# A change to a kernel

A Trainium2 kernel in Tile. Each change is traced through the code before it is run; then its result is given, and at the end why.

## The inputs

From the reference program:

~~~python
D_MODEL = 1024
BATCH = 1
SEQ = 1024
DEPTH = 1
HEAD_DIM = 64
ATTN_GROUPS = ((128, 1), (512, 4), (2048, 16))
N_GROUPS = len(ATTN_GROUPS)
ATTN_HEADS_PER_GROUP = 4
ATTN_GROUP_WIDTH = ATTN_HEADS_PER_GROUP * HEAD_DIM
Q_BLOCK = 128
ROPE_THETA = 10000.0
RWKV_HEADS = 8
RWKV_WIDTH = RWKV_HEADS * HEAD_DIM
DECAY_LORA = 32
ICLR_LORA = 32
GATE_LORA = 96
RWKV_GN_EPS = 64e-5
D_FF = 4 * D_MODEL
PLE_DIM = 256
NORM_EPS = 1e-6
ATTN_QKV_COLS = 3 * N_GROUPS * ATTN_GROUP_WIDTH
RWKV_SPLITS = (RWKV_WIDTH, 2 * RWKV_WIDTH, 3 * RWKV_WIDTH,
               3 * RWKV_WIDTH + DECAY_LORA, 3 * RWKV_WIDTH + DECAY_LORA + ICLR_LORA)
RWKV_COLS = 3 * RWKV_WIDTH + DECAY_LORA + ICLR_LORA + GATE_LORA
GATE_COLS = 2 * D_MODEL
IN_COLS = ATTN_QKV_COLS + RWKV_COLS + GATE_COLS
kernel_name = 'hybrid_dilated_attn_rwkv7_gated_block'
~~~

The reference program's inputs, by name, type and shape:

~~~text
x: float32 [1, 1024, 1024]
p: float32 [1, 1, 1024, 256]
mix_pre_norm: float32 [1, 1024]
w_in: float32 [1, 1024, 6048]
rwkv_mu: float32 [1, 1696]
rwkv_w0: float32 [1, 512]
rwkv_w2: float32 [1, 32, 512]
rwkv_a0: float32 [1, 512]
rwkv_a2: float32 [1, 32, 512]
rwkv_g2: float32 [1, 96, 512]
rwkv_k_k: float32 [1, 512]
rwkv_k_a: float32 [1, 512]
rwkv_r_k: float32 [1, 8, 64]
rwkv_ln_w: float32 [1, 512]
rwkv_ln_b: float32 [1, 512]
w_attn_up: float32 [1, 256, 1024]
w_rwkv_up: float32 [1, 512, 1024]
w_out: float32 [1, 1024, 1024]
mix_post_norm: float32 [1, 1024]
ffn_pre_norm: float32 [1, 1024]
w_ff_in: float32 [1, 1024, 4096]
w_ff_out: float32 [1, 4096, 1024]
ffn_post_norm: float32 [1, 1024]
w_ple: float32 [1, 256, 1024]
w_ple_gate: float32 [1, 1024, 1024]
ple_post_norm: float32 [1, 1024]
~~~

## The kernel

This version passes the check below. Parts that the changes do not touch are left out, as marked.

~~~python
import math
from contextlib import ExitStack
import numpy as np
import concourse.bass as bass
import concourse.tile as tile
from concourse import mybir
from concourse._compat import with_exitstack
F32 = mybir.dt.float32
F32R = mybir.dt.float32r
AF = mybir.ActivationFunctionType
OP = mybir.AluOpType
AX = mybir.AxisListType
PSUM = bass.MemoryType.PSUM
DRAM = bass.MemoryType.DRAM
D = 1024
T = 1024
KT = D // 128
HD = 64
DILS = (1, 4, 16)
CH = 64
NCH = T // CH
RW = 512
NU = RW // 128
FF = 4096
EPS = 1e-6
GN_EPS = 64e-5
DECAY = math.exp(-0.5)
SCALE = HD ** -0.5
NEG = -1e30
MM = 0.2267
ENTER, LEAVE, FULL = 0.3, 0.2, 0.2
HOP = 0.15
ISSUE, LAND, LAND_BIG = 0.6, 2.3, 3.6
LEAD, SPARE, LAG = 0.4, 0.5, 0.4
OTHERS = {mybir.EngineType.DVE, mybir.EngineType.Activation, mybir.EngineType.Pool, mybir.EngineType.SP}
TABLE = {AF.Exp: 0, AF.Sqrt: 1, AF.Sigmoid: 2, AF.Tanh: 2}
C_ID, C_MASK, C_BLK, C_RST, C_EPS, C_GN = 0, 128, 256, 384, 512, 513
N_CS0 = 514
C_BAND, C_BD, C_SEL = N_CS0, N_CS0 + 256, N_CS0 + 384
N_CST = C_SEL + 768
P_MUR, P_MUK, P_MUV, P_MUX, P_W0, P_A0, P_KK, P_KA, P_RK, P_LW, P_LB = (
    0, 4, 8, 12, 14, 18, 22, 26, 30, 34, 38)
N_PRM = 42
def place(x):
    if not hasattr(x, "ap"):
        x = x[:]
    row = math.prod(x.tensor.shape[1:])
    (_, n), *free = x.ap
    p, f = divmod(x.offset, row)
    return x.tensor.name, (p, p + n, f, f + 1 + sum((k - 1) * s for s, k in free))
class Written:
    def __init__(self):
        self.tiles = {}
    def put(self, x, t, eng):
        name, (a, b, c, d) = place(x)
        old = self.tiles.get(name, [])
        self.tiles[name] = [w for w in old if w[0] < a or w[1] > b or w[2] < c or w[3] > d]
        self.tiles[name].append((a, b, c, d, t, eng))
    def since(self, x, eng):
        name, (a, b, c, d) = place(x)
        return max((w[4] + (0.0 if w[5] is eng else HOP) for w in self.tiles.get(name, ())
                    if w[0] < b and a < w[1] and w[2] < d and c < w[3]), default=0.0)
class Engine:
    def __init__(self, eng, order, fixed, per, shared=False):
        self.eng, self.order, self.fixed, self.per, self.shared = eng, order, fixed, per, shared
        self.end, self.table = 0.0, None
        self.spare = None
# ... lines 68 to 93 left out
class Loads:
    def __init__(self, eng, order):
        self.eng, self.order = eng, order
        self.end = self.bus = 0.0
    def dma_start(self, out_, in_):
        o = self.order
        self.end = max(self.end, o.t, o.written.since(in_, self)) + ISSUE
        self.bus = max(self.bus, self.end + 1.2) + 4e-6 * math.prod(out_.shape) / 0.39
        land = max(self.end + (LAND if math.prod(out_.shape[1:]) < 1024 or out_.shape[0] < 128 else LAND_BIG),
                   self.bus + 0.9 if o.exact else 0.0)
        o.written.put(out_, land, self)
        self.eng.dma_start(out_, in_)
        return land
class Order:
    def __init__(self):
        self.t = self.dep = 0.0
        self.exact = False
        self.chains = []
        self.jobs = []
        self.dense = []
        self.cur = self.nxt = None
        self.busy = {}
        self.form = None
        self.written = Written()
    def turn(self, form):
        if form != self.form:
            if self.form not in (None, "full"):
                self.t += LEAVE
            if form:
                self.t += FULL if form == "full" else ENTER
            self.form = form
    def spawn(self, gen, prio=1, after=0.0):
        self.chains.append([self.t + after, prio, gen])
        self.chains.sort(key=lambda c: c[1])
    def add(self, body, load=None, gate=None, late=False):
        self.dense.append((gate, load, body, late))
    def soon(self, t, job):
        jobs = [job]
        def due():
            yield max(t - self.t, 0.0) + 0.2
            if jobs:
                jobs.pop()()
        self.jobs.append(jobs)
        self.spawn(due(), 0)
    def pick(self):
        for i, (gate, load, body, late) in enumerate(self.dense):
            if gate() if gate else i == 0:
                del self.dense[i]
                return body(*load()) if load else body(), late
        return None
    def ahead(self):
        if self.nxt is None:
            self.nxt = self.pick()
# ... lines 147 to 183 left out
    def until(self, t):
        return max(t - self.t, 0.0) + LAG
    def free(self, *tags):
        while any(self.busy.get(g, 0.0) > self.t for g in tags):
            yield max(min(self.busy.get(g, 0.0) for g in tags) - self.t, 0.05)
    def first(self, tags, n=0):
        tags = sorted(tags, key=lambda g: self.busy.get(g, 0.0))
        return tags[:n] if n else tags[0]
    def hold(self, tag):
        self.busy[tag] = self.dep + LAG
@with_exitstack
def layer(ctx: ExitStack, tc: tile.TileContext, x, pT, wz, wup, w_out, wff1, w_ff2, w_ple, w_pleg,
          lora, prm, gains, cst, rope, out):
    nc = tc.nc
    PE = nc.tensor
    sch = Order()
    SY = Loads(nc.sync, sch)
    V = Engine(nc.vector, sch, 0.18, 0.00104, True)
    S = Engine(nc.scalar, sch, 0.16, 0.00092)
    G = Engine(nc.gpsimd, sch, 0.15, 0.0022)
    ctx.enter_context(tc.manual_schedule(engines={mybir.EngineType.PE}))
    const = ctx.enter_context(tc.tile_pool(name="const", bufs=1))
    small = ctx.enter_context(tc.tile_pool(name="small", bufs=4))
    wpool = ctx.enter_context(tc.tile_pool(name="w", bufs=2))
    dram = ctx.enter_context(tc.tile_pool(name="dram", bufs=1, space=DRAM))
    rpad = ctx.enter_context(tc.tile_pool(name="rpad", bufs=1, side="right"))
    const.tile([128, 16], F32, name="lp")
    rpad.tile([128, 56], F32, name="rp")
    o_scr = [dram.tile([128, T], F32, name=f"oscr{w}") for w in range(NU)]
    g_scr = [dram.tile([128, T], F32, name=f"gscr{j}") for j in range(16)]
    h_scr = [dram.tile([128, D], F32, name=f"hscr{i}") for i in range(8)]
    sa_scr = [dram.tile([128, T], F32, name=f"sascr{w}") for w in range(2 * NU)]
    bv_scr = [dram.tile([128, T], F32, name=f"bvscr{w}") for w in range(NU)]
    og_scr = [dram.tile([128, T], F32, name=f"ogscr{w}") for w in range(NU)]
    pk = [dram.tile([128, n, 2, 1024], F32, name=f"pk{x}") for x, n in (("g", KT), ("e", 4), ("l", 2))]
    done = set()
    def mm(out_, a, b, us, start=True, stop=True):
        PE.matmul(out_, a, b, start=start, stop=stop)
        m = math.prod(a.shape[1:])
        sch.turn("full" if a.shape[0] > 64 and m > 64 else (a.shape[0], m))
        sch.t = max(sch.t, sch.written.since(a, None) - 0.1, sch.written.since(b, None) - 0.1) + us
        sch.written.put(out_, sch.t, None)
        sch.dep = sch.t
    def tr(out_, a, us, idn=None):
        PE.transpose(out_, a, ident if idn is None else idn)
        sch.turn("full" if a.shape[0] > 64 else a.shape[0])
        sch.t = max(sch.t, sch.written.since(a, None) - 0.1) + us
        sch.written.put(out_, sch.t, None)
        sch.dep = sch.t
    def mm3(ps, pairs):
        n = len(pairs)
        for i, (ah, al, bh, bl) in enumerate(pairs):
            PE.matmul(ps, ah, bh, start=i == 0, stop=False)
            yield MM
            PE.matmul(ps, ah, bl, start=False, stop=False)
            yield MM
            PE.matmul(ps, al, bh, start=False, stop=i == n - 1)
            yield MM
    def now(gen):
        for us in gen:
            sch.t += us
            sch.dep = sch.t
    def wait(cond):
        while not cond():
            yield 0.1
    def chain_bank(shape, name, tags=("m0", "m1")):
        tag = sch.first(tags)
        yield from sch.free(tag)
        return psum.tile(shape, F32, name=name, tag=tag), tag
    def wload(src, n=1024):
        raw = wpool.tile([128, 1024], F32, name="wr")
        land = SY.dma_start(raw[:, :n], src)
        hi = wpool.tile([128, 1024], F32R, name="wh")
        lo = wpool.tile([128, 1024], F32R, name="wl")
        def split():
            S.activation(hi[:, :n], raw[:, :n], AF.Copy)
            G.tensor_tensor(lo[:, :n], raw[:, :n], hi[:, :n], OP.subtract)
        if ("X", 0) in done:
            sch.soon(land, split)
# ... lines 263 to 265 left out
    def rstd_of(ss, name):
        r = small.tile([128, 1], F32, name=name)
        S.activation(r, ss, AF.Sqrt, bias=eps, scale=1.0 / D)
        V.reciprocal(r, r)
        return r
    psum = ctx.enter_context(tc.tile_pool(name="ps", bufs=1, space=PSUM))
    ust = ExitStack()
    upool = ust.enter_context(tc.tile_pool(name="u", bufs=1, side="right"))
    uT = [[upool.tile([128, KT, 512], F32R, name=f"u{p}{h}") for h in range(2)] for p in "hl"]
    zn = [0]
    def zbank():
        tags = ("z0", "z1", "s0")
        if ("X", 0) in done and ("P", NU - 1, 1) not in done:
            tags = tags[0:2]
        zn[0] += 1
        return psum.tile([128, 512], F32, name="z", tag=tags[zn[0] % len(tags)])
    def zhalf(ps, hi, lo, h):
        yield from mm3(ps, [(hi[:, k * 128:k * 128 + 128], lo[:, k * 128:k * 128 + 128],
                             uT[0][h][:, k, :], uT[1][h][:, k, :]) for k in range(KT)])
    edges = const.tile([128, 2], F32, name="edges")
    zl = [[], []]
    with tc.tile_pool(name="xin", bufs=1) as xp:
        xts = [xp.tile([128, D], F32, name=f"xt{i}") for i in range(8)]
        def load_x(*tiles):
            for i in tiles:
                SY.dma_start(xts[i], x[i * 128:(i + 1) * 128, :])
        first_turn = tc.manual_schedule(engines=OTHERS - {mybir.EngineType.SP})
        first_turn.__enter__()
        g1 = xp.tile([1, D], F32, name="g1")
        SY.dma_start(g1, gains[0:1, :])
        load_x(0, 1)
        cs = const.tile([128, N_CS0], F32, name="cs")
# ... lines 298 to 300 left out
        one = xp.tile([128, 128], F32, name="one")
        V.memset(one, 1.0)
        warm = xp.tile([1, 128], F32, name="warm")
        S.activation(warm, one[0:1], AF.Sqrt)
        def keep_warm(n):
            keep = zbank()[:, 0:128]
            for i in range(n):
                mm(keep, one, one, 0.107)
        keep_warm(4)
        g0 = xp.tile([128, D], F32, name="g0")
        for b, c in enumerate((slice(0, 512), slice(512, 1024))):
            ps = psum.tile([128, 512], F32, name="gb", tag=f"s{b + 2}")
# ... lines 313 to 317 left out
        def stats(i):
            ss = small.tile([128, 1], F32, name="ss")
            us = xp.tile([128, D], F32, name="us", bufs=4)
            S.activation(us, xts[i], AF.Square, accum_out=ss)
            ub[i] = us, rstd_of(ss, "rs")
        def scale(i):
            us, r = ub[i]
            V.scalar_tensor_tensor(us, xts[i], r, g0, op0=OP.mult, op1=OP.mult)
        def u_tile(i):
            h, ts = i // 4, slice((i % 4) * 128, (i % 4) * 128 + 128)
            us = ub[i][0]
            for b in range(2):
                ps = psum.tile([128, 4, 128], F32, name="tp", tag=("m0", "m1", "s1", "s2")[tp[0] % 4])
                tp[0] += 1
                for k in range(4):
                    tr(ps[:, k, :], us[:, (4 * b + k) * 128:(4 * b + k + 1) * 128], 0.11)
                o = (slice(None), slice(4 * b, 4 * b + 4), ts)
                S.activation(uT[0][h][o], ps, AF.Copy)
                V.tensor_tensor(uT[1][h][o], ps, uT[0][h][o], OP.subtract)
        def z_quarter(n, q):
            h, ts = q // 2, slice((q % 2) * 256, (q % 2) * 256 + 256)
            if q % 2 == 0:
                zl[h].append(psum.tile([128, 512], F32, name="z", tag="s3") if h and n else zbank())
            hi, lo = wl[n]
            now(mm3(zl[h][n][:, ts], [(hi[:, k * 128:k * 128 + 128], lo[:, k * 128:k * 128 + 128],
                                       uT[0][h][:, k, ts], uT[1][h][:, k, ts]) for k in range(KT)]))
# ... lines 344 to 365 left out
        pr = const.tile([128, N_PRM], F32, name="pr")
        SY.dma_start(pr, prm)
        omu = const.tile([128, 14], F32, name="omu")
        V.tensor_scalar(omu, pr[:, 0:14], -1.0, 1.0, op0=OP.mult, op1=OP.add)
        oka = const.tile([128, NU], F32, name="oka")
        V.tensor_scalar(oka, pr[:, P_KA:P_KA + NU], -1.0, 1.0, op0=OP.mult, op1=OP.add)
    rt = ctx.enter_context(tc.tile_pool(name="rt", bufs=1, reuse_waits="tile"))
    TAGN = {"BT": 2048, "TM0": 4096, "TM1": 4096, "AR0": 2048, "AR1": 2048, "BK": 2048, "BK2": 2048, "UV": 2048,
# ... lines 374 to 376 left out
    BUFS = {"gst": 2}
    def rtile(shape, name, tag, dt=F32):
        n = 1
        for d in shape[1:]:
            n *= d
        assert n <= TAGN[tag], (shape, tag)
        return rt.tile(shape, dt, name=name, tag=tag, bufs=BUFS.get(tag, 1))
    def shift_half(dst, ps, h, mu, om, edge, early=False):
        lo, hi = h * 512, h * 512 + 512
        S.activation(dst[:, lo:hi], ps, AF.Copy, scale=om)
# ... lines 387 to 395 left out
        S.activation(part, ps, AF.Copy, scale=mu)
# ... lines 397 to 401 left out
    def add_z(wi, evac, gate=None):
        def body(hi, lo):
            for h in range(2):
                ps = zbank()
                yield from zhalf(ps, hi, lo, h)
                evac(h, ps)
        sch.add(body, lambda: wload(wz[wi]), gate)
    def add_gate(j):
        def evac(h, ps):
            st = rtile([128, 512], "gst", "gst")
            S.activation(st, ps, AF.Copy)
            SY.dma_start(g_scr[j][:, h * 512:(h + 1) * 512], st)
        add_z(32 + j, evac, lambda: True)
# ... lines 415 to 478 left out
    RKV = {}
    def add_rkv(w):
        RKV[w] = {}
        for n, nm, pc in ((0, "r", P_MUR), (1, "k", P_MUK), (2, "v", P_MUV)):
            def evac(h, ps, nm=nm, pc=pc):
                d = RKV[w]
                if h == 0:
                    d["x" + nm] = rtile([128, T], nm, nm)
                    d["e" + nm] = small.tile([128, 1], F32, name="edge")
                shift_half(d["x" + nm], ps, h, pr[:, pc + w:pc + w + 1], omu[:, pc + w:pc + w + 1],
                           d["e" + nm])
                if h:
                    d[nm] = d["x" + nm]
# ... lines 492 to 495 left out
    hb = [blk[:, 64 * h:64 * h + 1] for h in range(2)]
    def head_sums(src, hs):
        ps, tag = yield from chain_bank([128, 512], "hs")
        mm(ps, blk, src[:, hs], 0.86)
        return ps, tag
    k2 = lambda t: t.rearrange("p (k c) -> p k c", k=2)
    halves = (slice(0, 512), slice(512, 1024))
    cen = const.tile([128, 128], F32, name="cen")
    V.scalar_tensor_tensor(cen, blk, -1.0 / HD, ident, op0=OP.mult, op1=OP.add)
    c3 = lambda t: t.rearrange("p (c t) -> p c t", c=NCH)
    U = {}
    XY = {}
    def elementwise(w):
        yield from wait(lambda: ("lo", 1, w) in done and (w == 0 or ("bv", w - 1) in done))
        pc = lambda c: pr[:, c + w:c + w + 1]
        En = rtile([128, T], "En", "En")
        Ep = rtile([128, T], "Ep", "Ep")
        a = rtile([128, T], "a", "a")
        SY.dma_start(En, sa_scr[2 * w])
        t0 = SY.dma_start(a, sa_scr[2 * w + 1])
        yield from wait(lambda: sch.t >= t0 and "r" in RKV[w] and "k" in RKV[w])
        r, k = RKV[w]["r"], RKV[w]["k"]
        BK = rtile([128, NCH, 128], "BK", ("BK", "BK2")[w % 2])
        kk = rtile([128, T], "kk", "kk")
        S.activation(kk, k, AF.Square, scale=pc(P_KK))
# ... lines 521 to 527 left out
        ps, tag = yield from chain_bank([128, 512], "hs")
        for i in range(8):
            mm(ps[:, 2 * i:2 * i + 2], kk[:, i * 128:(i + 1) * 128], cs[:, C_BLK:C_BLK + 128:64], 0.215)
        rn = small.tile([128, 16], F32, name="rn", bufs=1)
# ... lines 532 to 541 left out
        S.activation(En, Ep, AF.Exp, scale=DECAY)
        S.activation(Ep, Ep, AF.Exp, scale=-DECAY)
        d1 = sch.dep
        wc = small.tile([128, NCH], F32, name="wc", bufs=3)
# ... lines 546 to 548 left out
        AR = rtile([128, 2, NCH, 64], "AR", f"AR{w % 2}")
# ... lines 550 to 567 left out
        TM = rtile([128, NCH, 2, 2, 64], "TM", f"TM{w % 2}")
        yield sch.until(max(sch.dep, d2))
        for g in range(4):
# ... lines 571 to 575 left out
            pa = [psum.tile([128, 4, 128], F32, name="A", tag=t) for t in tags]
# ... lines 577 to 590 left out
    def bonus(w, r):
        yield from wait(lambda: "v" in RKV[w])
        v = RKV[w]["v"]
        for hs in halves:
            ps, tag = yield from head_sums(r, hs)
            V.tensor_tensor(r[:, hs], ps, v[:, hs], OP.mult)
            sch.hold(tag)
        SY.dma_start(bv_scr[w], r)
        done.add(("bv", w))
    def invert(w):
        TA = U[w]["TM"][:, :, 0]
        Mp = rtile([64, 32, 32], "Mp", "MP")
        X = XY["t"][0:64].rearrange("q (t p) -> q t p", t=32)
# ... lines 604 to 611 left out
        def steps():
            for s in range(31):
                n = 31 - s
                pv = pt[:, 0:(s + 1) * n].rearrange("q (t p) -> q t p", t=n)
                V.tensor_tensor(pv, X[:, s:s + 1, 0:s + 1].to_broadcast([64, n, s + 1]),
                                Mp[:, s + 1:, s:s + 1].to_broadcast([64, n, s + 1]), OP.mult)
                V.tensor_tensor(X[:, s + 1:, 0:s + 1], X[:, s + 1:, 0:s + 1], pv, OP.add)
                yield s < 30
        V.spare = steps()
# ... lines 621 to 624 left out
        TN = U[w]["TN"] = rtile([64, 32, 64], "TN", "BT")
        TQ = rtile([64, 32, 32], "TQ", "MP")
# ... lines 627 to 653 left out
    def fold_v(w):
        yield from wait(lambda: ("E", w) in done and "v" in RKV[w])
        d = U[w]
        v, TM = RKV[w]["v"], d["TM"]
        UV = d["UV"] = rtile([128, NCH, 128], "UV", "UV")
# ... lines 659 to 666 left out
        for g in range(2):
# ... lines 668 to 674 left out
            sch.hold(tag)
        yield from wait(lambda: ("bv", w) in done and ("lo", 2, w) in done)
        done.add(("v", w))
    def fold(w):
# ... lines 679 to 730 left out
    def scan(w):
        d = U[w]
        AR, TM, wc = d["AR"], d["TM"], d["wc"]
        for c in range(1, NCH - 1):
            if c % 8 == 1:
                qb, tag = yield from chain_bank([128, 8, 64], "q", ("s0", "s1"))
            q = qb[:, (c - 1) % 8, :]
            mm(q, TM[:, c, 0].rearrange("p h k -> p (h k)"), AR[:, 0, c - 1], 0.113)
            V.scalar_tensor_tensor(AR[:, 0, c], q, wc[:, c:c + 1], AR[:, 0, c], op0=OP.mult, op1=OP.add)
            sch.hold(tag)
            yield None
    def read_out(w):
        d = U[w]
        AR, TM, UV = d["AR"], d["TM"], d["UV"]
# ... lines 745 to 761 left out
    def post(w, b, ps, tag):
        pc = lambda c: pr[:, c + w:c + w + 1]
        ts = halves[b]
# ... lines 765 to 767 left out
        ps = ps.rearrange("p c t -> p (c t)")
# ... lines 769 to 779 left out
        ps, tag = yield from chain_bank([128, 512], "hv")
        for i in range(4):
            mm(ps[:, 2 * i:2 * i + 2], sq[:, i * 128:(i + 1) * 128], cs[:, C_BLK:C_BLK + 128:64], 0.215)
        vc = small.tile([128, 8], F32, name="vc", bufs=2)
# ... lines 784 to 789 left out
        ps, tag = yield from chain_bank([128, 512], "yt")
        for i in range(4):
            tr(ps[:, i * 128:(i + 1) * 128], rb[:, i * 128:(i + 1) * 128], 0.11)
        V.scalar_tensor_tensor(yc, yc, pc(P_LW), ps, op0=OP.mult, op1=OP.mult)
        sch.hold(tag)
        V.tensor_tensor(yc, yc, bv, OP.add)
        V.scalar_tensor_tensor(og, yc, pc(P_LB), og, op0=OP.add, op1=OP.mult)
        stored[0] = SY.dma_start(o_scr[w][:, ts], og)
        done.add(("P", w, b))
    def prepare():
        for w in range(NU):
            yield from wait(lambda: w < 2 or ("F", w - 2) in done)
            yield from elementwise(w)
    def inverses():
        yield from wait(lambda: ("lo", 2, NU - 1) in done)
        XY["t"] = rtile([128, T], "xy", "px")
        for w in range(NU):
            yield from wait(lambda: ("E", w) in done)
            yield from invert(w)
    def rwkv():
        for w in range(NU):
            yield from fold_v(w)
            yield from wait(lambda: ("T", w) in done)
            yield from fold(w)
            yield from scan(w)
            yield from read_out(w)
    GORD = (2, 1, 0)
    A = {}
    rope_t, MD, NAT = {}, {}, {}
    def attn_ok(n, x):
        if n < 2:
            return (("S", NU - 2) in done and ("E", NU - 1) in done and ("bv", NU - 1) in done
                    and (x < 2 or n == 0 or ("vk", 0) in done and ("v", NU - 1) in done))
        return (("Q", n - 2) if x < 2 else ("vk", n - 1)) in done
    def add_attn(n):
# ... lines 825 to 827 left out
        L = T // d
        base = 14 + (g * 2 + hp) * 3
        A[n] = {}
        def permuted(dst, ps, h):
            S.activation(dst.rearrange("p (r i) -> p i r", r=d)[:, h * (L // 2):(h + 1) * (L // 2), :],
                         ps.rearrange("p (i r) -> p i r", r=d), AF.Copy)
        def turned(z, sw):
            G.tensor_tensor(sw, sw, rope_t[g][:, 1], OP.mult)
            V.tensor_tensor(z, z, rope_t[g][:, 0], OP.mult)
            yield max(G.end - sch.t, 0.0) + 1.0
            V.tensor_tensor(z, z, sw, OP.add)
            A[n].setdefault("qk", []).append(V.end + 0.5)
# ... lines 840 to 854 left out
        def v_evac(h, ps):
            if h == 0:
                A[n]["vx"] = rtile([128, T], "v", "v" if n else "TM0")
            permuted(A[n]["vx"], ps, h)
            if h == 1:
                A[n][2] = A[n]["vx"]
                A[n]["t"] = sch.dep
# ... lines 862 to 864 left out
    def attention():
        yield from wait(lambda: ("P", NU - 1, 1) in done)
        in_turn.__exit__(None, None, None)
        V.shared = False
# ... lines 869 to 871 left out
        def stat(n=4):
            c = col[0]
            col[0] += 8 * n
            return st[:, c:c + 8 * n].rearrange("p (a b) -> p a b", b=n)
        SB = rtile([128, 4, 2, 256], "SB", "BK")
        PB = rtile([128, 4, 4, 128], "PB", "UV")
        vkb = rtile([128, 2, 8, 128], "vkb", "BT")
        def turn(n):
            yield from wait(lambda: 2 in A[n])
            yield sch.until(A[n]["t"])
            for b in range(2):
                ps, tag = yield from chain_bank([128, 4, 128], "av", ("s1", "s2"))
                for i in range(4):
                    tr(ps[:, i, :], A[n][2][:, (4 * b + i) * 128:(4 * b + i + 1) * 128], 0.107)
                S.activation(vkb[:, n % 2, 4 * b:4 * b + 4, :], ps, AF.Copy)
                sch.hold(tag)
            done.add(("vk", n))
        def at_last(n):
            yield from turn(n)
            if n == 5:
                sraw.append(rtile([128, 768], "sraw", "v"))
                SY.dma_start(sraw[0], cst[:, C_SEL:C_SEL + 768])
        def nat(g):
            NAT[g] = yield from natural(g, stat)
# ... lines 896 to 898 left out
        OTA = rtile([128, 2, 2, T], "OTA", "TM0")
        OTB = rtile([128, 2, 2, T], "OTB", "TM1")
        OT = {g: (OTA[:, 0], OTA[:, 1], OTB[:, 0])[i] for i, g in enumerate(GORD)}
# ... lines 902 to 904 left out
        B = {}
        po = None
        def scores(r):
# ... lines 908 to 912 left out
            sps = [psum.tile([128, 2, 256], F32, name="sc", tag=f"m{h}") for h in range(2)]
# ... lines 914 to 920 left out
            for b in blocks(r):
# ... lines 922 to 929 left out
                nm = small.tile([128, 2], F32, name="nm")
# ... lines 931 to 938 left out
        def turns(r):
            for b in blocks(r):
                nk = B[r, b][0] // 128
                tp = psum.tile([128, 4, 128], F32, name="pt", tag=f"s{1 + b % 2}")
# ... lines 943 to 945 left out
                P = PB[:, b % 4]
# ... lines 947 to 981 left out
        def asked(r):
            return r < 24 and len(A[r // 4].get("qk", ())) == 2 and sch.t >= max(A[r // 4]["qk"]) + LAG
        while o < 24:
            yield from wait(lambda: (asked(s) or t < s or o < t) and (o == t or ("vk", o // 4) in done))
            yield from sch.free("m0", "m1", "s1", "s2", "s3")
            sch.dep = sch.t
            at = s, t, o
            if at[2] < at[1]:
                if o % 2 == 0:
                    po = psum.tile([128, 4, 128], F32, name="po", tag="s3")
# ... lines 992 to 1001 left out
        load_or(3, V)
        yield from wait(lambda: len(NAT) == 3)
        sel = rtile([128, 6, 128], "sel", "px", F32R)
        V.tensor_copy(sel.rearrange("p a b -> p (a b)"), sraw[0])
        yield from combine(OT, OTB[:, 1], stat, sel)
    def natural(g, stat):
        src = MD[g]
# ... lines 1009 to 1021 left out
        ps, tag = yield from chain_bank([128, 64], "rc")
# ... lines 1023 to 1031 left out
        M, den, t2 = stat(), stat(), stat()
# ... lines 1033 to 1098 left out
    def mgpool():
        if not mg_:
            ust.close()
            mg_["p"] = ctx.enter_context(tc.tile_pool(name="mg", bufs=1, side="right", reuse_waits="tile"))
        return mg_["p"]
    def mtile(p, h, shape, name, dt):
        return mgpool().tile(shape, dt, name=name, tag=f"mt{p}{h}")
# ... lines 1106 to 1108 left out
    def bank(tags=("s1", "s2", "s3")):
        zi[0] += 1
        return psum.tile([128, 512], F32, name="bk", tag=tags[zi[0] % len(tags)])
    def load_or(w, eng):
        raw = wpool.tile([128, 1024], F32, name="wr")
        land = SY.dma_start(raw, o_scr[w])
        hl = rtile([128, 2, T], "orw", ("AR0", "AR1", "BK", "UV")[w], F32R)
        def split():
            S.activation(hl[:, 0], raw, AF.Copy)
            eng.tensor_tensor(hl[:, 1], raw, hl[:, 0], OP.subtract)
        sch.soon(land, split)
        orT[w] = (hl[:, 0], hl[:, 1])
# ... lines 1121 to 1130 left out
            def gates():
                for g in gt:
                    S.activation(g, g, AF.Sigmoid)
# ... lines 1134 to 1149 left out
                        mT[p][h] = mtile("hl"[p], h, [128, KT, 512], f"mt{p}{h}", F32R)
# ... lines 1151 to 1160 left out
    GA, GB = ("TM0", "TM1"), ("AR0", "AR1", "BK", "UV")
    def pieces(tags, name, dt):
        out_ = []
        for tag in tags:
            n = TAGN[tag] // 1024
            t = rtile([128, n, 1024], name, tag, dt)
            out_ += [t[:, i] for i in range(n)]
        return out_
    class Split:
        def __init__(self, pcs):
            self.p = [k2(t) for t in pcs]
        def __getitem__(self, key):
            _, k, t = key
            return self.p[k // 2][:, k % 2, t]
    def wsplit(raw_src, outs, shape=None, eng=G, eng2=V):
        raw = wpool.tile([128, 1024], F32, name="wr")
        raw = k2(raw) if shape else raw
        SY.dma_start(raw, raw_src)
        for i, (hi, lo, sl) in enumerate(outs):
            S.activation(hi, raw if sl is None else raw[:, sl], AF.Copy)
            (eng2 if i else eng).tensor_tensor(lo, raw if sl is None else raw[:, sl], hi, OP.subtract)
    def wo_half(c, tags):
        pcs = pieces(tags, f"wo{c}", F32R)
        res = []
        for i in range(4):
            hi, lo = k2(pcs[i]), k2(pcs[4 + i])
            wsplit(w_out[256 * i:256 * i + 256, halves[c]].rearrange("(k p) c -> p k c", p=128),
                   [(hi, lo, None)], 2, G if c else V)
            res += [(hi[:, k, :], lo[:, k, :]) for k in range(2)]
        return res
    def tok(i):
        return i // 4, slice((i % 4) * 128, (i % 4) * 128 + 128)
    wo = {}
    y0 = {}
    ss0 = const.tile([128, 8], F32, name="ss0")
# ... lines 1196 to 1229 left out
    def ss2(srcs, jks):
        sc = small.tile([128, 2], F32, name="sc")
        for c in range(2):
            S.activation(jks[c], srcs[c], AF.Square, accum_out=sc[:, c:c + 1])
        ss = small.tile([128, 1], F32, name="ss")
        V.tensor_tensor(ss, sc[:, 0:1], sc[:, 1:2], OP.add)
        return rstd_of(ss, "rs")
    def put_T(srcs, hi, lo, i):
        ts = slice(i * 128, i * 128 + 128)
        for b in range(2):
            ps, tag = yield from chain_bank([128, 4, 128], "tp")
            for k in range(4):
                tr(ps[:, k, :], srcs[b][:, k * 128:(k + 1) * 128], 0.107)
            if isinstance(hi, Split):
                for q in range(2):
                    o = 2 * b + q
                    S.activation(hi.p[o][:, :, ts], ps[:, 2 * q:2 * q + 2, :], AF.Copy)
                    V.tensor_tensor(lo.p[o][:, :, ts], ps[:, 2 * q:2 * q + 2, :], hi.p[o][:, :, ts],
                                    OP.subtract)
            else:
                o = (slice(None), slice(4 * b, 4 * b + 4), ts)
                S.activation(hi[o], ps, AF.Copy)
                V.tensor_tensor(lo[o], ps, hi[o], OP.subtract)
            sch.hold(tag)
    def mixed(i, ps):
        h = i // 4
        yield from wait(lambda: i == 0 or ("M", i - 1) in done and (i < 2 or i - 2 in t_f))
        if i == 4:
            for p in range(2):
                fT[p][1] = mtile("hl"[p], 0, [128, KT, 512], f"f1{p}", F32R)
        xt = gn["x"][i % 2]
        hh = [gn["h"][:, i % 2, c] for c in range(2)]
        ss = small.tile([128, 1], F32, name="ss")
        S.activation(rtile([128, 512], "jk", "gst"), ps, AF.Square, accum_out=ss)
        V.tensor_tensor(hh[1], ps, gn["m"][:, halves[1]], OP.mult)
        V.tensor_tensor(ss, ss, ss0[:, i:i + 1], OP.add)
        r = rstd_of(ss, "rs")
        for c, y in ((0, y0[i // 2][:, i % 2]), (1, hh[1])):
            V.scalar_tensor_tensor(hh[c], y, r, xt[:, halves[c]], op0=OP.mult, op1=OP.add)
            SY.dma_start(h_scr[i][:, halves[c]], hh[c])
        r = ss2(hh, [xt[:, halves[0]], xt[:, halves[1]]])
        for c in range(2):
            V.scalar_tensor_tensor(hh[c], hh[c], r, gn["f"][:, halves[c]], op0=OP.mult, op1=OP.mult)
        done.add(("M", i))
        yield sch.until(sch.dep + 0.3)
        yield from put_T(hh, fT[0][h], fT[1][h], i % 4)
        t_f[i] = sch.dep + 0.1
    NP = FF // 256
    MUL = (3, 6, 5, 2, 4, 1, 7)
    LEFT = {1: (0, 3, OP.add), 2: (1, 3, OP.add), 3: (0,), 4: (3,), 5: (0, 2, OP.add), 6: (1, 0, OP.subtract),
            7: (2, 3, OP.subtract)}
    RIGHT = {1: (0, 3, OP.add), 2: (0,), 3: (1, 3, OP.subtract), 4: (2, 0, OP.subtract), 5: (3,),
             6: (0, 1, OP.add), 7: (2, 3, OP.add)}
    QUARTER = ((7, 5), (4, 6))
    tot = {}
    raw_h, raw_w, duo = {}, {}, {}
    last = {}
    def totals():
        for p, (x, y) in enumerate(QUARTER):
            t = mtile("hl"[p], 1, [128, 2, 4, 512], f"tot{p}", F32)
            tot[x], tot[y] = t[:, 0], t[:, 1]
        for x, tag in ((1, "BT"), (2, "AR0"), (3, "AR1")):
            tot[x] = rtile([128, 4, 512], "tot", tag)
    def acc(i, c):
        return tot[QUARTER[i // 4][c]][:, i % 4]
    SHARE = {1: ((7, OP.add), (6, OP.add)), 2: ((4, OP.add), (6, OP.subtract)), 3: ((5, OP.add), (6, OP.add)),
             4: ((4, OP.add), (7, OP.add)), 5: ((5, OP.add), (7, OP.subtract)), 6: ((6, OP.add),),
             7: ((7, OP.add),)}
    SINCE = {5: 10, 3: 11, 4: 12, 2: 13, 1: 14}
    folds = []
    def collect(p, i):
        for x, y, t, op in folds[:2]:
            G.tensor_tensor(tot[x][:, t], tot[x][:, t], tot[y][:, t], op)
        del folds[:2]
        if SINCE.get(i) == p + 1:
            folds.extend((x, i, t, op) for t in range(4) for x, op in SHARE[i] if x != i)
    def ff1_half(ps, hi, lo, h):
        return mm3(ps, [(hi[:, k * 128:(k + 1) * 128], lo[:, k * 128:(k + 1) * 128],
                         fT[0][h][:, k, slice(0, 512)], fT[1][h][:, k, slice(0, 512)]) for k in range(KT)])
    def ff1_evac(ps, j, h):
        p, x = j // 2, 2 * (j % 2) + h
        if p not in raw_h:
            raw_h[p] = rtile([128, 4, 512], "hr", ("BK", "UV")[p % 2])
        f1 = rtile([128, 512], "f1", "gst")
        S.activation(f1, ps, AF.Relu)
        S.activation(raw_h[p][:, x], f1, AF.Square)
        if x == 3 and p == NP - 1:
            last_split(1, (1,), ())
    def last_split(k, hs, ws):
        if k not in last:
            if k == 0:
                last["h"] = rtile([128, 4, 512], "lh", "BK", F32R)
                last["w"] = [rtile([128, 1024], "lw", t, F32R) for t in ("r", "k")]
            last[k] = (rtile([128, 2, 512], "lhl", ("Ep", "En")[k], F32R),
                       rtile([128, 1024], "lwl", ("kk", "MP")[k], F32R))
        for h in hs:
            x = 2 * k + h
            S.activation(last["h"][:, x], raw_h[NP - 1][:, x], AF.Copy)
            V.tensor_tensor(last[k][0][:, h], raw_h[NP - 1][:, x], last["h"][:, x], OP.subtract)
        for _ in ws:
            SY.dma_start(last["w"][k].bitcast(F32), pk[2][:, k, 0])
            SY.dma_start(last[k][1].bitcast(F32), pk[2][:, k, 1])
    def load_w2(p):
        if p == NP - 1:
            return
        if p % 2 == 0:
            raw_w[p] = [rtile([128, 1024], "w2r", t) for t in ("r", "k")]
        else:
            t = rtile([128, 2, 1024], "w2r", "BK2")
            raw_w[p] = [t[:, 0], t[:, 1]]
        for k in range(2):
            SY.dma_start(raw_w[p][k], w_ff2[(2 * p + k) * 128:(2 * p + k + 1) * 128, :])
    def split2(src, tag, spare, eng):
        if len(src) == 3:
            t = rtile([128, 512], "sum", spare)
            G.tensor_tensor(t, *src)
        else:
            t = src[0]
        d = rtile([128, 2, 512], "duo", tag, F32R)
        S.activation(d[:, 0], t, AF.Copy)
        eng.tensor_tensor(d[:, 1], t, d[:, 0], OP.subtract)
        return d
    def prep(n):
        p, i = n // 7, MUL[n % 7]
        if p >= NP - 1:
            return
        hq = [raw_h[p][:, x] for x in range(4)]
        wq = [raw_w[p][x // 2][:, halves[x % 2]] for x in range(4)]
        pick = lambda q, spec: [q[x] for x in spec[:2]] + list(spec[2:])
        duo[n] = (split2(pick(hq, LEFT[i]), ("Ep", "En", "a")[n % 3], ("ex", "py")[n % 2], V),
                  split2(pick(wq, RIGHT[i]), ("kk", "MP", "px")[n % 3], "pg", G))
    def product(n):
        p, i = n // 7, MUL[n % 7]
        prep(n + 2)
        a, b = duo.pop(n)
        if not tot:
            totals()
        for t in range(4):
            ts = slice(t * 128, t * 128 + 128)
            ps = bank(("s1", "s2", "s3", "m0", "m1"))
            yield from mm3(ps, [(a[:, 0, ts], a[:, 1, ts], b[:, 0], b[:, 1])])
            if p == 0:
                V.tensor_copy(tot[i][:, t], ps)
                continue
            for x, op in SHARE[i] if p >= SINCE.get(i, NP) else ((i, OP.add),):
                V.tensor_tensor(tot[x][:, t], tot[x][:, t], ps, op)
        collect(p, i)
    gp = {}
    row = lambda w, k: w[k * 128:(k + 1) * 128, :]
    GP = ([(pk[1], k, row(w_ple, k)) for k in range(2)]
          + [(pk[1], 2 + h, pT[:, halves[h]].rearrange("(k p) c -> p k c", p=128)) for h in range(2)]
          + [(pk[2], k, row(w_ff2, FF // 128 - 2 + k)) for k in range(2)]
          + [(pk[0], k, row(w_pleg, k)) for k in range(KT)])
    def part(n):
        u, x = n // 3 - 3, n % 3
        if not 0 <= u < 2 * len(GP) or x == 1:
            return
        dst, k, src = GP[u // 2]
        c = halves[u % 2]
        if x == 0:
            gp["t"] = rtile([128, 2, 512], "gp", "v", F32R)
            SY.dma_start(gp["t"][:, 0].bitcast(F32), src[:, c] if len(src.shape) == 2 else src[:, u % 2])
            return
        raw, hi = gp["t"][:, 0].bitcast(F32), gp["t"][:, 1]
        lo = rtile([128, 512], "gpl", "yc", F32R)
        S.activation(hi, raw, AF.Copy)
        V.tensor_tensor(lo, raw, hi, OP.subtract)
        SY.dma_start(dst[:, k, 0, c], hi.bitcast(F32))
        SY.dma_start(dst[:, k, 1, c], lo.bitcast(F32))
    def ff1(j):
        def body(hi, lo):
            p = j // 2
            if j == 3:
                last["turn"] = tc.manual_schedule(engines={mybir.EngineType.SP})
                last["turn"].__enter__()
            muls = iter(range(7 * p - 7 + 4 * (j % 2), 7 * p - 7 + (7 if j % 2 else 4)))
            for h in range(0 if j > 2 else 1, 2):
                ps = zbank()
                g = ff1_half(ps, hi, lo, h)
                for k in range(2):
                    for _ in range(12):
                        yield next(g)
                    if k:
                        for _ in g:
                            pass
                        ff1_evac(ps, j, h)
                    for n in [x for _ in range(1 if j > 2 else 2) for x in (next(muls, None),) if x is not None]:
                        yield from product(n)
                        part(n)
# ... lines 1419 to 1427 left out
    def third():
        if "third" not in last:
            raw = rtile([128, 1024], "w3", "MP")
            land = SY.dma_start(raw, wff1[2])
            w = rtile([128, 2, 1024], "w3", "BK2", F32R)
            def split():
                S.activation(w[:, 0], raw, AF.Copy)
                G.tensor_tensor(w[:, 1], raw, w[:, 0], OP.subtract)
            sch.soon(land, split)
            last["third"] = (w[:, 0], w[:, 1])
        return last["third"]
# ... lines 1439 to 1452 left out
        def load():
            w = wload(wff1[0]), wload(wff1[1])
            third()
            return w
        sch.add(body, load, late=True)
# ... lines 1458 to 1479 left out
    P = {}
    def e_weights(n):
        t = rtile([128, 2, 1024], "pe", ("AR1", "AR0", "BT", "UV")[n], F32R)
        SY.dma_start(t.bitcast(F32), pk[1][:, n])
        if n < 2:
            for x, w in zip(P.setdefault("w", ([], [])), (t[:, 0], t[:, 1])):
                x.append(w)
        else:
            P[f"p{n - 2}"] = [k2(t[:, 0]), k2(t[:, 1])]
    def last_weights():
        pg = pieces(GA, "wpg", F32R)
        P["wpg"] = [[Split(pg[4 * p:4 * p + 4]), mtile("hl"[p], 0, [128, KT, 512], "wpg", F32R)]
                    for p in range(2)]
        P["g3"] = rtile([128, D], "g3", "v")
        SY.dma_start(P["g3"], gains[3:4, :].to_broadcast([128, D]))
        def chain():
            land = 0.0
            for c in range(2):
                for k in range(0, KT, 2):
                    for p in range(2):
                        w = P["wpg"][p][c]
                        yield max(SY.bus - 4.0 - sch.t, 0.0)
                        land = SY.dma_start((w.p[k // 2] if c == 0 else w[:, k:k + 2, :]).bitcast(F32),
                                            pk[0][:, k:k + 2, p, halves[c]])
                yield max(land - sch.t, 0.0)
                done.add(("wpg", c))
            e_weights(3)
        sch.spawn(chain(), 2)
    def ple_tiles():
        t = rtile([128, 2, D], "sg", "BK")
        P["sg"] = [rtile([128, D], "sg", t) for t in ("Ep", "En", "kk")] + [t[:, 0]]
        P["g4"] = rtile([128, D], "g4", "MP")
        SY.dma_start(P["g4"], gains[4:5, :].to_broadcast([128, D]))
    def e_operands(i, c):
        h, ts = tok(i)
        p = P[f"p{h}"]
        return [(p[0][:, k, ts], p[1][:, k, ts], P["w"][0][k][:, c], P["w"][1][k][:, c]) for k in range(2)]
    def e_ahead(i):
        def body():
            if i == 0:
                t = rtile([128, 2, D], "eg", "BK2")
                P["eg"] = [t[:, 0], t[:, 1]] + [rtile([128, D], "eg", t) for t in ("a", "px")]
            for c in halves:
                ps = bank()
                yield from mm3(ps, e_operands(i, c))
                S.activation(P["eg"][i][:, c], ps, AF.Copy)
        sch.add(body)
    E_LOADS = (7 * NP - 19, 7 * NP - 15, 7 * NP - 11)
    hT = {}
    hls = {}
    def hl_load(i):
        hl = [rtile([128, 512], "hl", (("ex", "py"), ("yc", "pg"))[i % 2][c]) for c in range(2)]
        hls[i] = hl, [SY.dma_start(hl[c], h_scr[i][:, halves[c]]) for c in range(2)][1]
    def finish(i):
        yield from wait(lambda: i == 0 or ("H", i - 1) in done)
        a = [acc(i, 0), acc(i, 1)]
        hl, land = hls[i]
        if i < 7:
            hl_load(i + 1)
        yield sch.until(land if i else sch.dep)
        r = ss2(a, [rtile([128, 512], "j", "gst") for c in range(2)])
        for c in range(2):
            V.scalar_tensor_tensor(a[c], a[c], r, P["g3"][:, halves[c]], op0=OP.mult, op1=OP.mult)
        for c in range(2):
            (G if c and i else V).tensor_tensor(a[c], a[c], hl[c], OP.add)
        done.add(("H", i))
        yield sch.until(sch.dep + 0.3)
        yield from wait(lambda: i == 0 or i - 1 in hT and (i < 2 or ("G", i - 2) in done))
        hi = wpool.tile([128, KT, 128], F32R, name="wh")
        lo = wpool.tile([128, KT, 128], F32R, name="wl")
        yield from put_T(a, hi, lo, 0)
        hT[i] = (hi, lo, sch.dep + 0.1)
    def gate_mm(i):
        def body():
# ... lines 1554 to 1557 left out
            for c in range(2):
                while ("wpg", c) not in done:
                    yield 0.0
                ps = zbank()
                yield from mm3(ps, [(hi[:, k, :], lo[:, k, :], wpg[0][c][:, k, slice(0, 512)],
                                     wpg[1][c][:, k, slice(0, 512)]) for k in range(KT)])
                S.activation(P["sg"][i % 4][:, halves[c]], ps, AF.Sigmoid)
            if i == 7:
                warm = small.tile([128, 1], F32, name="ss")
                S.activation(warm, P["sg"][i % 4][:, D - 1:D], AF.Sqrt)
            done.add(("G", i))
        sch.add(body, None, lambda: ("wpg", 0) in done and i in hT and sch.t >= hT[i][2])
    def e_mm(i):
        def body():
            sg, eg = P["sg"][i % 4], P["eg"][i % 4]
            cols = halves if i < 7 else (halves[0], slice(512, 768), slice(768, 1024))
            sc = small.tile([128, 4], F32, name="sc")
# ... lines 1575 to 1590 left out
            if i == 7:
                r = small.tile([128, 1], F32, name="rs")
# ... lines 1593 to 1625 left out
_INS = ["x", "pT", "wz", "wup", "w_out", "wff1", "w_ff2", "w_ple", "w_pleg", "lora", "prm", "gains",
        "cst", "rope"]
def _constants():
# ... lines 1629 to 1651 left out
    for g, d in enumerate(DILS):
        order = np.arange(T).reshape(T // d, d).T.reshape(-1)
        rope[g, 0] = np.tile(cos[:, order], (4, 1))
        rope[g, 1] = np.tile(np.concatenate([-sin[:, order], sin[:, order]]), (2, 1))
    return c, rope
def _tiles(w, cols):
    k, n = w.shape[0] // 128, w.shape[1] // 128
    return np.ascontiguousarray(w.reshape(k, 128, n, 128).transpose(2, 1, 0, 3).reshape(n, 128, k * 128))
def _layout(inp):
    g = {k: np.asarray(v) for k, v in inp.items()}
    w = g["w_in"][0]
    A, R = 3 * 768, 1696
# ... lines 1664 to 1703 left out
def kernel(**inputs):
# ... lines 1705 to 1710 left out
    for name in _INS:
        a = np.ascontiguousarray(lay[name])
        arrays[f"in_{name}_dram"] = a
        args.append(nc.dram_tensor(f"in_{name}_dram", a.shape, mybir.dt.from_np(a.dtype),
                                   kind="ExternalInput").ap())
    args.append(nc.dram_tensor("out_0_dram", (T, D), F32, kind="ExternalOutput").ap())
# ... lines 1717 to 1721 left out
~~~

## The check

Each version is built for the chip and then run in the instruction-level simulator with its race detector on. The run must end, and the outputs must be finite and agree with the reference within bounds. A version can fail by a data race, a semaphore race, a deadlock, NaN or inf, wrong values, a read of memory that it has not written, or a refusal by the build. The simulator fills memory that was never written with NaN and refuses most reads of bytes that still belong to an earlier tile. Tile gives a tile its slot at its first write; tiles of one tag take their slots in the order in which the code first writes them, while other ready work may be reordered; a deadlock over slots is found when the kernel is built.

## Change 1, to the kernel above

~~~diff
--- before.py
+++ after.py
@@ -230,14 +230,14 @@
         sch.t = max(sch.t, sch.written.since(a, None) - 0.1) + us
         sch.written.put(out_, sch.t, None)
         sch.dep = sch.t
-    def mm3(ps, pairs):
+    def mm3(ps, pairs, start=True):
         n = len(pairs)
         for i, (ah, al, bh, bl) in enumerate(pairs):
-            PE.matmul(ps, ah, bh, start=i == 0, stop=False)
+            PE.matmul(ps, ah, bh, start=start and i == 0, stop=False, skip_group_check=not start)
             yield MM
-            PE.matmul(ps, ah, bl, start=False, stop=False)
+            PE.matmul(ps, ah, bl, start=False, stop=False, skip_group_check=not start)
             yield MM
-            PE.matmul(ps, al, bh, start=False, stop=i == n - 1)
+            PE.matmul(ps, al, bh, start=False, stop=i == n - 1, skip_group_check=not start)
             yield MM
     def now(gen):
         for us in gen:
@@ -1275,34 +1275,17 @@
         yield from put_T(hh, fT[0][h], fT[1][h], i % 4)
         t_f[i] = sch.dep + 0.1
     NP = FF // 256
-    MUL = (3, 6, 5, 2, 4, 1, 7)
-    LEFT = {1: (0, 3, OP.add), 2: (1, 3, OP.add), 3: (0,), 4: (3,), 5: (0, 2, OP.add), 6: (1, 0, OP.subtract),
-            7: (2, 3, OP.subtract)}
-    RIGHT = {1: (0, 3, OP.add), 2: (0,), 3: (1, 3, OP.subtract), 4: (2, 0, OP.subtract), 5: (3,),
-             6: (0, 1, OP.add), 7: (2, 3, OP.add)}
-    QUARTER = ((7, 5), (4, 6))
-    tot = {}
+    MUL = (2, 1, 6, 5, 3, 7, 4)
+    INTO = {1: (0, 0), 6: (1, 0), 5: (1, 1), 3: (0, 1), 7: (1, 1), 4: (1, 0), 2: (0, 0)}
+    FIRST = (2, 1, 7)
+    tot = []
     raw_h, raw_w, duo = {}, {}, {}
     last = {}
     def totals():
-        for p, (x, y) in enumerate(QUARTER):
-            t = mtile("hl"[p], 1, [128, 2, 4, 512], f"tot{p}", F32)
-            tot[x], tot[y] = t[:, 0], t[:, 1]
-        for x, tag in ((1, "BT"), (2, "AR0"), (3, "AR1")):
-            tot[x] = rtile([128, 4, 512], "tot", tag)
+        for m in range(2):
+            tot.append(mtile("hl"[m], 1, [128, 2, 4, 512], f"tot{m}", F32))
     def acc(i, c):
-        return tot[QUARTER[i // 4][c]][:, i % 4]
-    SHARE = {1: ((7, OP.add), (6, OP.add)), 2: ((4, OP.add), (6, OP.subtract)), 3: ((5, OP.add), (6, OP.add)),
-             4: ((4, OP.add), (7, OP.add)), 5: ((5, OP.add), (7, OP.subtract)), 6: ((6, OP.add),),
-             7: ((7, OP.add),)}
-    SINCE = {5: 10, 3: 11, 4: 12, 2: 13, 1: 14}
-    folds = []
-    def collect(p, i):
-        for x, y, t, op in folds[:2]:
-            G.tensor_tensor(tot[x][:, t], tot[x][:, t], tot[y][:, t], op)
-        del folds[:2]
-        if SINCE.get(i) == p + 1:
-            folds.extend((x, i, t, op) for t in range(4) for x, op in SHARE[i] if x != i)
+        return tot[i // 4][:, c, i % 4]
     def ff1_half(ps, hi, lo, h):
         return mm3(ps, [(hi[:, k * 128:(k + 1) * 128], lo[:, k * 128:(k + 1) * 128],
                          fT[0][h][:, k, slice(0, 512)], fT[1][h][:, k, slice(0, 512)]) for k in range(KT)])
@@ -1339,41 +1322,65 @@
             raw_w[p] = [t[:, 0], t[:, 1]]
         for k in range(2):
             SY.dma_start(raw_w[p][k], w_ff2[(2 * p + k) * 128:(2 * p + k + 1) * 128, :])
-    def split2(src, tag, spare, eng):
-        if len(src) == 3:
-            t = rtile([128, 512], "sum", spare)
-            G.tensor_tensor(t, *src)
-        else:
-            t = src[0]
+    def split2(t, tag, eng):
         d = rtile([128, 2, 512], "duo", tag, F32R)
         S.activation(d[:, 0], t, AF.Copy)
         eng.tensor_tensor(d[:, 1], t, d[:, 0], OP.subtract)
         return d
+    ops = {}
+    def operands(p, i):
+        a = [raw_h[p][:, x] for x in (0, 2, 1, 3)]
+        b = [raw_w[p][x // 2][:, halves[x % 2]] for x in range(4)]
+        if i in (1, 2, 4):
+            ops["a", i] = a[{1: 0, 2: 1, 4: 3}[i]]
+        if i in (1, 2, 3):
+            ops["b", i] = b[{1: 0, 2: 2, 3: 3}[i]]
+        if i == 6:
+            if "ws" not in last:
+                last["ws"] = rtile([128, 4, 512], "ws", "BT")
+            s1, s2 = (rtile([128, 512], "sum", x) for x in ("ex", "py"))
+            t1, t2 = (last["ws"][:, 2 * (p % 2) + x] for x in range(2))
+            G.tensor_tensor(s1, a[2], a[3], OP.add)
+            G.tensor_tensor(t1, b[1], b[0], OP.subtract)
+            G.tensor_tensor(s2, s1, a[0], OP.subtract)
+            G.tensor_tensor(t2, b[3], t1, OP.subtract)
+            ops["a", 5], ops["a", 6], ops["b", 5], ops["b", 6] = s1, s2, t1, t2
+        if i == 3:
+            ops["a", 3] = rtile([128, 512], "sum", "ex")
+            G.tensor_tensor(ops["a", 3], a[1], ops["a", 6], OP.subtract)
+        if i == 7:
+            ops["a", 7] = rtile([128, 512], "sum", "py")
+            ops["b", 7] = ops["b", 5]
+            G.tensor_tensor(ops["a", 7], a[0], a[2], OP.subtract)
+            G.tensor_tensor(ops["b", 7], b[3], b[1], OP.subtract)
+        if i == 4:
+            ops["b", 4] = ops["b", 6]
+            G.tensor_tensor(ops["b", 4], b[2], ops["b", 6], OP.subtract)
+        return ops["a", i], ops["b", i]
     def prep(n):
         p, i = n // 7, MUL[n % 7]
         if p >= NP - 1:
             return
-        hq = [raw_h[p][:, x] for x in range(4)]
-        wq = [raw_w[p][x // 2][:, halves[x % 2]] for x in range(4)]
-        pick = lambda q, spec: [q[x] for x in spec[:2]] + list(spec[2:])
-        duo[n] = (split2(pick(hq, LEFT[i]), ("Ep", "En", "a")[n % 3], ("ex", "py")[n % 2], V),
-                  split2(pick(wq, RIGHT[i]), ("kk", "MP", "px")[n % 3], "pg", G))
+        a, b = operands(p, i)
+        duo[n] = (split2(a, ("Ep", "En", "a")[n % 3], V),
+                  split2(b, ("kk", "MP", "px")[n % 3], G))
+    chain = [None] * 4
     def product(n):
         p, i = n // 7, MUL[n % 7]
         prep(n + 2)
         a, b = duo.pop(n)
         if not tot:
             totals()
+        m, c = INTO[i]
         for t in range(4):
             ts = slice(t * 128, t * 128 + 128)
-            ps = bank(("s1", "s2", "s3", "m0", "m1"))
-            yield from mm3(ps, [(a[:, 0, ts], a[:, 1, ts], b[:, 0], b[:, 1])])
-            if p == 0:
-                V.tensor_copy(tot[i][:, t], ps)
-                continue
-            for x, op in SHARE[i] if p >= SINCE.get(i, NP) else ((i, OP.add),):
-                V.tensor_tensor(tot[x][:, t], tot[x][:, t], ps, op)
-        collect(p, i)
+            if i in FIRST:
+                chain[t] = bank(("s1", "s2", "s3", "m0", "m1"))
+            yield from mm3(chain[t], [(a[:, 0, ts], a[:, 1, ts], b[:, 0], b[:, 1])], i in FIRST)
+            if p == 0 and i in (2, 6, 5, 3):
+                V.tensor_copy(tot[m][:, c, t], chain[t])
+            else:
+                V.tensor_tensor(tot[m][:, c, t], tot[m][:, c, t], chain[t], OP.add)
     gp = {}
     row = lambda w, k: w[k * 128:(k + 1) * 128, :]
     GP = ([(pk[1], k, row(w_ple, k)) for k in range(2)]
@@ -1524,7 +1531,7 @@
                 yield from mm3(ps, e_operands(i, c))
                 S.activation(P["eg"][i][:, c], ps, AF.Copy)
         sch.add(body)
-    E_LOADS = (7 * NP - 19, 7 * NP - 15, 7 * NP - 11)
+    E_LOADS = (7 * NP - 19, 7 * NP - 15, 7 * NP - 9)
     hT = {}
     hls = {}
     def hl_load(i):
~~~

### Trace

1. Hunks in order.
- `mm3` gains `start=True`. With `start=False` no matmul clears, and `skip_group_check` is set.
- `MUL` is reordered. `INTO` and `FIRST` replace `LEFT`, `RIGHT`, `QUARTER`, `SHARE`, `SINCE`, `folds` and `collect`.
- `tot` becomes a list of two `mtile` tiles, and tags BT, AR0 and AR1 lose their totals.
- `acc` reads `tot[i // 4][:, c, i % 4]`.
- `split2` loses its sum. `operands` builds sums in tags ex and py and in a new tile `ws` on BT.
- `prep` and `product` use them. `chain` keeps four PSUM tiles across products, on tags s1, s2, s3, m0, m1.
- `E_LOADS[2]` goes from 101 to 103 (NP = 16).

2. Is the algebra right? In `raw_h`, x = 2*(j%2)+h, so x is (k block, token half). The list `(0, 2, 1, 3)` gives a = A11, A12, A21, A22, and b = B11, B12, B21, B22.
- Products 2 and 1 are A12·B21 and A11·B11.
- For i=6: s1 = A21+A22, t1 = B12-B11, s2 = s1-A11, t2 = B22-t1. Product 6 is s2·t2 and product 5 is s1·t1.
- Product 3 is (A12-s2)·B22, product 7 is (A11-A21)·(B22-B12), and product 4 is A22·(B21-t2).

These are Winograd's seven, with the sign of product 4 such that it is added.

3. Do the chains give the four quarters? Order is 2, 1, 6, 5, 3, 7, 4.
- P2 opens a chain and goes to (0,0). P1 opens a new one and goes to (0,0), so C11 = P1+P2.
- P6 continues: P1+P6 to (1,0). P5 continues: P1+P6+P5 to (1,1). P3 continues: P1+P6+P5+P3 to (0,1), which is C12.
- P7 opens a chain and goes to (1,1), giving P1+P6+P5+P7 = C22. P4 continues: P7+P4 to (1,0), giving P1+P6+P7+P4 = C21.

Every value matches.

4. First trip, p = 0: copies happen for 2, 6, 5 and 3, which target (0,0), (1,0), (1,1) and (0,1). The adds 1, 7 and 4 target (0,0), (1,1) and (1,0), each already copied. No total is read before it is written.

5. Shape of `acc`: `tot[m]` is [128, 2, 4, 512] and is written at `[:, c, t]` as [128, 512]. `acc(i, c)` reads token half i//4, column half c, tile i%4. They agree.

6. PSUM accumulation. The Trainium skill's PSUM page says a matmul without `first_mm` adds where the bit is set, and `first_mm` clears the whole bank in the quadrants written. Each chain tile fills one bank and is opened by a full 128x512 write. VectorE reads do not alter bits. A chain read after product 1 and continued by product 6 therefore adds. The page permits a synchronised read in mid-group, and Tile orders that read before the next write to the same tile, so PE and DVE do not meet in the bank.

7. Could a chain's bank be handed out while the chain lives? Call the five banks 0 to 4.
- Product 2 takes 0,1,2,3. Product 1 takes 4,0,1,2; each of 0, 1 and 2 held a product 2 chain, already evacuated in the trace.
- Products 6, 5 and 3 keep 4,0,1,2. Product 7 takes 3,4,0,1, with old chains 4, 0 and 1 last used in product 3. Product 4 keeps 3,4,0,1.
- The next product 2 takes 2,3,4,0. Bank 2 is long finished; 3, 4 and 0 ended in product 4.

A middle trip is the same rotation shifted by 12 mod 5 = 2. PE never waits for a later PE instruction here.

8. Other users of those tags between products? `zbank` uses z0, z1 and s0 only. `put_T` takes m0/m1 from the generators `mixed` and `finish`. `ff1(2)` reads half 1 of `fT`, which needs `mixed(7)` to have finished `put_T`. `finish` reads `acc`, final only after p = 15. `e_ahead` calls `bank()`, but it is a dense body, not an interleaved chain. The body of `fill` is left out; the printed `pick` takes whole bodies. Nothing printed enters a live chain.

9. Are the raw quadrants written before `prep` reads them? In `ff1(2p+1)`, h=0, k=1, `ff1_evac` writes x=2 and then product(7p-2) runs prep(7p): i=2 reads a[1], x=2. This is just in time. Next, h=1, k=0: product(7p-1) runs prep(7p+1), i=1, x=0. Then x=3 is written. product(7p) in the next `ff1` runs prep(7p+2), i=6, reading x=1, 3 and 0. All are written. For p=1 the loop with j=3 has both halves, so the same holds. prep(0) and prep(1) are called in omitted lines. prep(0) now needs x=2 of p=0, where it formerly needed x=0; prep(1) needs x=0. Their place relative to the evacuations of j=1 is not visible, and no fault can be derived.

10. Lifetime in ex and py. prep(6) writes ex=s1 and py=s2, and splits s2. prep(5) splits s1. prep(3) takes a new ex tile and reads py. prep(7) takes a new py tile, after s2's last reader. The next p's prep(6) retakes both after their splits. No read goes to a replaced tile.

11. `ws`: 4*512 = 2048 elements equals TAGN["BT"]. t1 is overwritten by b7 after the split of product 5 and after t2 was computed. t2 is overwritten in place by B21-t2 after the split of product 6. Tile orders these by region. Alternate p use slots 0,1 and 2,3. First use is prep(2) inside product(0), the same call where BT formerly received `tot[1]`.

12. End of BT: the last access is prep(104) (i=4, p=14), run inside product(102). `e_weights(2)` takes BT at 103. The omitted call site presumably counts products; 103 then falls after prep(104), whereas 101 would not. AR1 and AR0 at 93 and 97 have no total left to protect.

13. Last trip for `raw_h[14]` (BK) and `raw_w[14]` (r, k): the final reads are at prep(104) for x=3 and k, and at prep(103) for r. The old tuple read r last at prep(103) (`RIGHT[1]` with 0,3) and k at 104. The `last_split` reuse meets the same last read points. Duo tags by n%3 are unchanged: slot n+2 is that of n-1, whose matmuls precede.

14. Operand legality: the GpSimd sums read and write SBUF only. VectorE adds have one PSUM input. The matmul operands remain F32R from `duo`. `skip_group_check` is a builder argument the Trainium skill does not describe. Rounding grows slightly with nested sums, but hi/lo splitting keeps near-fp32 accuracy.

15. Removed names: no printed line still uses `collect`, `folds`, `SHARE` or `tot[x]` by product number. `ff2_last` is left out. `chain` in `last_weights` is local to it.

16. Weighing: no fault follows from the printed lines. The riskiest new access is the continuing accumulation in a held bank, closed by the rotation of step 7 (`if i in FIRST: chain[t] = bank(...)`). Next is the read of x=2 by prep(7p), closed for p ≥ 1 by `ff1_evac` preceding the product loop. The residue is the unseen prep(0). The forecast is a pass.

Verdict before the run: it passes the check (chance of passing: 82 in 100).

### Result

The version passed the check. It also gave the right result on a Trainium2 chip.

## Why change 1 passed

A near version read memory that it had not written, or went out of bounds:

~~~text
RuntimeError: Attempt to read data for sbuf tensor hr_8657 (id: 636) accessed memory that's potentially conflicting with
  - wo1_7831 (line 383, id: 552)
~~~

From that version to this one:

~~~diff
--- before.py
+++ after.py
@@ -1276,7 +1276,7 @@
         t_f[i] = sch.dep + 0.1
     NP = FF // 256
-    MUL = (1, 6, 5, 3, 7, 4, 2)
+    MUL = (2, 1, 6, 5, 3, 7, 4)
     INTO = {1: (0, 0), 6: (1, 0), 5: (1, 1), 3: (0, 1), 7: (1, 1), 4: (1, 0), 2: (0, 0)}
-    FIRST = (1, 7, 2)
+    FIRST = (2, 1, 7)
     tot = []
     raw_h, raw_w, duo = {}, {}, {}
@@ -1378,5 +1378,5 @@
                 chain[t] = bank(("s1", "s2", "s3", "m0", "m1"))
             yield from mm3(chain[t], [(a[:, 0, ts], a[:, 1, ts], b[:, 0], b[:, 1])], i in FIRST)
-            if p == 0 and i in (1, 6, 5, 3):
+            if p == 0 and i in (2, 6, 5, 3):
                 V.tensor_copy(tot[m][:, c, t], chain[t])
             else:
~~~

The tightest place is the order in `MUL` against the evacuation of `raw_h`. In `ff1(2p+1)` the products are 7p-3, 7p-2 and 7p-1. `ff1_evac` writes x=2 just before product(7p-2), which runs prep(7p). Product(7p-1) runs prep(7p+1) at h=1, k=0, before x=3 is written at k=1.

With `MUL = (2, 1, 6, 5, 3, 7, 4)`, prep(7p) reads x=2, prep(7p+1) reads x=0, and i=6, whose `G.tensor_tensor(s1, a[2], a[3], OP.add)` reads x=1 and x=3, falls to prep(7p+2) inside product(7p), in the next `ff1`. Every read follows its write.

In the near version i=6 stood second, so prep(7p+1) read x=3 too early. For p=1 that is prep(8) in product(6) with j=3. The `hr` tile then has no data there and its bytes still show `wo1`, as the message says. Whether prep(8) or the left-out prep(1) tripped first is not shown. Tile takes dependencies from the accesses already traced, so a read traced before its write gets no dependency on it. Product 2 opened its own chain in both versions, and `FIRST` is only tested for membership, so its new order changes nothing. The `p == 0` tuple changes because product 2 now reaches total (0, 0) before product 1 and must copy, not add.

The trace in hindsight. The forecast was right. Step 9 decided it: it places i=6 in product(7p), after x=3 is written. Step 11 is false: "the same call where BT formerly received `tot[1]`". Product(0) only made the `tile()` call; the slot came at the first write, the copy for i=1, which was product(5). Step 8 rests on left-out lines: a chain spans two `ff1` bodies (products 7p+1 to 7p+4), so whole bodies alone do not keep `bank()` off a live one. Steps 9 (prep(0)), 12 and 15 also lean on left-out lines. The pass settles these for this build, and the chip result agrees. Step 16 ranked the held bank above the read order that the near version broke.

To carry over. When a change reorders products whose operands are prepared ahead, list for each prepared index the pieces it reads and compare them with the evacuation just before that call, at the body boundary above all.
